# Staging of the modulation weights in the operand pool during the head, and the order of merge and head-1 jobs in the DeltaNet loop

A Trainium2 kernel in Tile, reviewed for correctness before it was run.

## The reference

~~~python
import math
import jax
import jax.numpy as jnp
from jax import lax
import numpy as np
D_MODEL = 1024
BATCH = 1
SEQ = 1024
DEPTH = 1
GRID_W = 64
CTX_LEN = 256
F_GROUPS = 4
F_GROUP_DIM = 128
F_WIDTH = F_GROUPS * F_GROUP_DIM
DN_HEADS = 8
DN_HEAD_DIM = 128
DN_WIDTH = DN_HEADS * DN_HEAD_DIM
CONV_K = 3
CHUNK = 64
N_DIR = 2
IN_SPLITS = (F_WIDTH, F_WIDTH, 3 * DN_WIDTH, DN_WIDTH, N_DIR * DN_HEADS, N_DIR * DN_HEADS, D_MODEL, D_MODEL)
IN_COLS = sum(IN_SPLITS)
IN_OFFSETS = tuple(int(o) for o in np.cumsum(IN_SPLITS)[:-1])
DEEPNORM_ALPHA = (2 * DEPTH) ** 0.25
DEEPNORM_BETA = (8 * DEPTH) ** -0.25
EPS = 1e-6
kernel_name = 'hybrid_fourier_deltanet_dit'
def layer_norm(x):
    xf = x.astype(jnp.float32)
    mu = jnp.mean(xf, axis=-1, keepdims=True)
    var = jnp.mean(jnp.square(xf - mu), axis=-1, keepdims=True)
    return ((xf - mu) * lax.rsqrt(var + EPS)).astype(x.dtype)
def l2_normalize(x):
    xf = x.astype(jnp.float32)
    return xf * lax.rsqrt(jnp.sum(xf * xf, axis=-1, keepdims=True) + EPS)
def sincos_2d(rows, cols, dim, dtype):
    quarter = dim // 4
    omega = 1.0 / (10000.0 ** (jnp.arange(quarter, dtype=jnp.float32) / quarter))
    pr = jnp.arange(rows, dtype=jnp.float32)[:, None] * omega
    pc = jnp.arange(cols, dtype=jnp.float32)[:, None] * omega
    er = jnp.concatenate([jnp.sin(pr), jnp.cos(pr)], axis=-1)
    ec = jnp.concatenate([jnp.sin(pc), jnp.cos(pc)], axis=-1)
    pe = jnp.concatenate([jnp.broadcast_to(er[:, None, :], (rows, cols, dim // 2)),
                          jnp.broadcast_to(ec[None, :, :], (rows, cols, dim // 2))], axis=-1)
    return pe.reshape(rows * cols, dim).astype(dtype)
def centred_depthwise_conv(x, w):
    n = x.shape[1]
    pad = w.shape[0] // 2
    xp = jnp.pad(x, ((0, 0), (pad, pad), (0, 0)))
    out = xp[:, 0:n] * w[0]
    for j in range(1, w.shape[0]):
        out = out + xp[:, j:j + n] * w[j]
    return out
def gated_delta_chunked(q, k, v, beta, g, s0):
    f32 = jnp.float32
    bsz, n, h, dk = q.shape
    dv = v.shape[-1]
    nc = n // CHUNK
    def to_chunks(t):
        t = t.astype(f32).reshape((bsz, nc, CHUNK) + t.shape[2:])
        return jnp.moveaxis(t, 3, 1)
    q = to_chunks(q) * (dk ** -0.5)
    k = to_chunks(k)
    v = to_chunks(v)
    beta = to_chunks(beta)
    gc = jnp.cumsum(to_chunks(g), axis=-1)
    idx = jnp.arange(CHUNK)
    tril = idx[:, None] >= idx[None, :]
    strict = idx[:, None] > idx[None, :]
    decay = jnp.exp(jnp.where(tril, gc[..., :, None] - gc[..., None, :], -jnp.inf))
    kb = k * beta[..., None]
    a_mat = jnp.where(strict, jnp.einsum('bhnid,bhnjd->bhnij', kb, k) * decay, 0.0) + jnp.eye(CHUNK, dtype=f32)
    rhs = jnp.concatenate([v * beta[..., None], kb * jnp.exp(gc)[..., None]], axis=-1)
    sol = lax.linalg.triangular_solve(a_mat, rhs, left_side=True, lower=True, unit_diagonal=True)
    u, w = sol[..., :dv], sol[..., dv:]
    qk = jnp.where(tril, jnp.einsum('bhnid,bhnjd->bhnij', q, k) * decay, 0.0)
    def step(s, xs):
        q_c, k_c, u_c, w_c, qk_c, gc_c = xs
        v_new = u_c - jnp.einsum('bhcd,bhde->bhce', w_c, s)
        o_c = (jnp.einsum('bhcd,bhde->bhce', q_c * jnp.exp(gc_c)[..., None], s)
               + jnp.einsum('bhij,bhje->bhie', qk_c, v_new))
        g_last = gc_c[..., -1]
        k_dec = k_c * jnp.exp(g_last[..., None] - gc_c)[..., None]
        s = s * jnp.exp(g_last)[..., None, None] + jnp.einsum('bhcd,bhce->bhde', k_dec, v_new)
        return s, o_c
    xs = tuple(jnp.moveaxis(t, 2, 0) for t in (q, k, u, w, qk, gc))
    s_final, o = lax.scan(step, s0.astype(f32), xs)
    o = jnp.transpose(o, (1, 0, 3, 2, 4)).reshape(bsz, n, h, dv)
    return o, s_final
def deltanet_branch(qkv, dn_gate, beta_raw, decay_raw, conv_w, a_log, dt_bias, norm_w, w_dn_out, s0_f, s0_b):
    bsz, n, _ = qkv.shape
    qkv = jax.nn.silu(centred_depthwise_conv(qkv, conv_w))
    q, k, v = jnp.split(qkv, 3, axis=-1)
    q = l2_normalize(q.reshape(bsz, n, DN_HEADS, DN_HEAD_DIM))
    k = l2_normalize(k.reshape(bsz, n, DN_HEADS, DN_HEAD_DIM))
    v = v.reshape(bsz, n, DN_HEADS, DN_HEAD_DIM)
    beta = jax.nn.sigmoid(beta_raw.astype(jnp.float32)).reshape(bsz, n, N_DIR, DN_HEADS)
    g = -jnp.exp(a_log.astype(jnp.float32)) * jax.nn.softplus(
        decay_raw.astype(jnp.float32).reshape(bsz, n, N_DIR, DN_HEADS) + dt_bias.astype(jnp.float32))
    o_f, s_f = gated_delta_chunked(q, k, v, beta[:, :, 0], g[:, :, 0], s0_f)
    flip = lambda t: jnp.flip(t, axis=1)
    o_b, s_b = gated_delta_chunked(flip(q), flip(k), flip(v), flip(beta[:, :, 1]), flip(g[:, :, 1]), s0_b)
    o = o_f + flip(o_b)
    o = o * lax.rsqrt(jnp.mean(o * o, axis=-1, keepdims=True) + EPS) * norm_w.astype(jnp.float32)
    o = o.astype(qkv.dtype).reshape(bsz, n, DN_WIDTH) * jax.nn.silu(dn_gate)
    return o @ w_dn_out, s_f, s_b
def fourier_branch(f_val, f_gate, w_fmix, w_f_out):
    bsz, n, _ = f_val.shape
    u = f_val.astype(jnp.float32).reshape(bsz, n, F_GROUPS, F_GROUP_DIM)
    mixed = jnp.fft.fft2(u, axes=(1, 3), norm='ortho').real.astype(f_val.dtype)
    mixed = jnp.einsum('bngc,gcd->bngd', mixed, w_fmix).reshape(bsz, n, F_WIDTH)
    return (mixed * jax.nn.silu(f_gate)) @ w_f_out
def merge_branches(r_f, r_d, y_f, y_d, w_out):
    return (jax.nn.sigmoid(r_f) * y_f + jax.nn.sigmoid(r_d) * y_d) @ w_out
def setup_inputs(seed: int = 0) -> dict:
    key = jax.random.key(seed)
    ks = jax.random.split(key, 17)
    f32 = jnp.float32
    def nrm(k, shape, scale):
        return jax.random.normal(k, shape, f32) * scale
    x = nrm(ks[0], (BATCH, SEQ, D_MODEL), 1.0)
    c = nrm(ks[1], (BATCH, D_MODEL), 1.0)
    ctx = nrm(ks[2], (BATCH, CTX_LEN, D_MODEL), 1.0)
    c_ctx = nrm(ks[3], (D_MODEL,), 1.0)
    w_mod = nrm(ks[4], (DEPTH, D_MODEL, 3 * D_MODEL), 0.5 * D_MODEL ** -0.5)
    b_mod = nrm(ks[5], (DEPTH, 3 * D_MODEL), 0.02)
    w_in = nrm(ks[6], (DEPTH, D_MODEL, IN_COLS), D_MODEL ** -0.5)
    conv_w = nrm(ks[7], (DEPTH, CONV_K, 3 * DN_WIDTH), CONV_K ** -0.5)
    a_log = jnp.log(jax.random.uniform(ks[8], (DEPTH, N_DIR, DN_HEADS), f32, 1.0, 16.0))
    dt = jnp.exp(jax.random.uniform(ks[9], (DEPTH, N_DIR, DN_HEADS), f32, math.log(1e-3), math.log(1e-1)))
    dt_bias = dt + jnp.log(-jnp.expm1(-dt))
    dn_norm_w = 1.0 + nrm(ks[10], (DEPTH, DN_HEAD_DIM), 0.02)
    w_dn_out = nrm(ks[11], (DEPTH, DN_WIDTH, D_MODEL), DEEPNORM_BETA * DN_WIDTH ** -0.5)
    w_fmix = nrm(ks[12], (DEPTH, F_GROUPS, F_GROUP_DIM, F_GROUP_DIM), F_GROUP_DIM ** -0.5)
    w_f_out = nrm(ks[13], (DEPTH, F_WIDTH, D_MODEL), DEEPNORM_BETA * F_WIDTH ** -0.5)
    w_out = nrm(ks[14], (DEPTH, D_MODEL, D_MODEL), DEEPNORM_BETA * D_MODEL ** -0.5)
    ln_g = 1.0 + nrm(ks[15], (DEPTH, D_MODEL), 0.02)
    ln_b = nrm(ks[16], (DEPTH, D_MODEL), 0.02)
    return {'x': x, 'c': c, 'ctx': ctx, 'c_ctx': c_ctx, 'w_mod': w_mod, 'b_mod': b_mod,
            'w_in': w_in, 'conv_w': conv_w, 'a_log': a_log, 'dt_bias': dt_bias,
            'dn_norm_w': dn_norm_w, 'w_dn_out': w_dn_out, 'w_fmix': w_fmix, 'w_f_out': w_f_out,
            'w_out': w_out, 'ln_g': ln_g, 'ln_b': ln_b}
def reference(x, c, ctx, c_ctx, w_mod, b_mod, w_in, conv_w, a_log, dt_bias, dn_norm_w,
              w_dn_out, w_fmix, w_f_out, w_out, ln_g, ln_b):
    n_lat = x.shape[1]
    rows = n_lat // GRID_W
    x = x + sincos_2d(rows, GRID_W, D_MODEL, x.dtype)[None]
    for l in range(DEPTH):
        mod_x = jax.nn.silu(c) @ w_mod[l] + b_mod[l]
        mod_c = jax.nn.silu(c_ctx) @ w_mod[l] + b_mod[l]
        shift_x, scale_x, gate_x = jnp.split(mod_x[:, None, :], 3, axis=-1)
        shift_c, scale_c, gate_c = jnp.split(mod_c, 3, axis=-1)
        h_x = layer_norm(x) * (1.0 + scale_x) + shift_x
        h_c = layer_norm(ctx) * (1.0 + scale_c) + shift_c
        p_x = jnp.split(h_x @ w_in[l], IN_OFFSETS, axis=-1)
        p_c = jnp.split(h_c @ w_in[l], IN_OFFSETS, axis=-1)
        zero_state = jnp.zeros((ctx.shape[0], DN_HEADS, DN_HEAD_DIM, DN_HEAD_DIM), jnp.float32)
        y_dn_c, s_f, s_b = deltanet_branch(p_c[2], p_c[3], p_c[4], p_c[5], conv_w[l], a_log[l], dt_bias[l],
                                           dn_norm_w[l], w_dn_out[l], zero_state, zero_state)
        y_dn_x, _, _ = deltanet_branch(p_x[2], p_x[3], p_x[4], p_x[5], conv_w[l], a_log[l], dt_bias[l],
                                       dn_norm_w[l], w_dn_out[l], s_f, s_b)
        y_f_x = fourier_branch(p_x[0], p_x[1], w_fmix[l], w_f_out[l])
        out_x = merge_branches(p_x[6], p_x[7], y_f_x, y_dn_x, w_out[l])
        x_next = layer_norm(DEEPNORM_ALPHA * x + gate_x * out_x) * ln_g[l] + ln_b[l]
        if l + 1 < DEPTH:
            y_f_c = fourier_branch(p_c[0], p_c[1], w_fmix[l], w_f_out[l])
            out_c = merge_branches(p_c[6], p_c[7], y_f_c, y_dn_c, w_out[l])
            ctx = layer_norm(DEEPNORM_ALPHA * ctx + gate_c * out_c) * ln_g[l] + ln_b[l]
        x = x_next
    return x
_drawn_inputs = setup_inputs
def setup_inputs(seed=0):
    import zlib
    import numpy as np
    out = dict(_drawn_inputs(seed))
    spreads = {}
    factors = {'ctx': 8.0,
     'c_ctx': 8.0,
     'b_mod': 8.0,
     'a_log': 8.0,
     'dt_bias': 6.395,
     'dn_norm_w': 180.849,
     'ln_g': 22.608,
     'ln_b': 23.165,
     'w_fmix': 4.782,
     'w_f_out': 4.876}
    for name, (base, spread) in spreads.items():
        noise = np.random.default_rng([zlib.crc32(name.encode()), seed]).standard_normal(out[name].shape)
        drawn = base * np.exp(spread * noise) if base else spread * noise
        out[name] = jnp.asarray(drawn.astype(out[name].dtype))
    for name, factor in factors.items():
        out[name] = (out[name] * factor).astype(out[name].dtype)
    return out
~~~

## The kernel before

This version passed the check below.

Parts that the change does not touch are left out, as marked.

~~~python
import heapq
import itertools
import sys
from contextlib import ExitStack
import numpy as np
import concourse.bass as bass
import concourse.tile as tile
from concourse import mybir
F32 = mybir.dt.float32
F32R = mybir.dt.float32r
BF16 = mybir.dt.bfloat16
I32 = mybir.dt.int32
AF = mybir.ActivationFunctionType
ALU = mybir.AluOpType
PSUM = bass.MemoryType.PSUM
DRAM = bass.MemoryType.DRAM
P = 128
D = 1024
NT = 1024
NX = 256
KT = D // P
HEADS = 8
NCH = NT // P
NXC = NX // P
NU = NCH + NXC
GROUPS = (range(0, 4), range(4, 8), range(8, NU))
TAKE = (2, 1, 1, 2, 1, 1, 2, 1, 5)
TMP, VTS, EBUFS = 3, 1, 2
ORD = (1, 2)
EARLY = 4
PLAN = ((2, 2, 1), (0, 2, 1), (0, 2, 1), (0, 2, 1))
CUTS = {6: (0, 6), 10: (6, 10)}
HALF = 2
WH = 2
WM = 6
FINE = 1
AHEAD = 4
EARLIER = (1, 2, 5, 8)
AWAY = 'q'
FROM = 3
TQ = 0
WO = 2
RAW = {2: 'wraw', 3: 'wraw', 6: 'whi', 7: 'wlo'}
OVER = 9
NORM = 'AAVVAAAVAA'
EVAC = 'AAAAAAAAAAAAAAAAAAAAAAAA'
LOS = 'PPVPPPVPVPVPVPVP'
LOW = 'VPVPVPVP'
ADDS = 'PPPPPPPP'
ORDER = 'w0 w1 x0 x3 x4 x7 x1 x2 w2 w3 Z0 w4 w5 x5 x6 w6 w7 w8 w9 B0 w10 F0 C0 C1 w11 w12 w14 w13 w15 a1 a3 m0 a0 m1 a5 a6 a7 m2 a2 a4 m3 n0 t0 m4 m5 m8 u0 n1 m6 m7 t1 t2 u1 t3 m9 d0 d1 d2 p14 p12 p13 p15 d3 m10 m11 b0 b1 k0 n2 u2 m12 m13 T0 b2 m14 m15 d4 u3 T1 d5 b3 d6 d7 c0 c2 c1 c3 b4 b5 c4 c5 c6 c7 b6 b7 l0 l1 l2 l3 l4 l5 l6 l7'
EPS = 1e-6
ALPHA = 2.0 ** 0.25
NEG = -1e30
QSCALE = 128.0 ** -0.5
BLK_FVAL, BLK_FGATE, BLK_Q, BLK_K, BLK_V, BLK_DG, BLK_RF, BLK_RD = 0, 4, 8, 16, 24, 32, 40, 48
HOP, SAME = 60, 35
HOPS = {('ACT', 'DVE'): 32, ('DVE', 'ACT'): 36, ('PE', 'ACT'): 40, ('PE', 'DVE'): 40, ('ACT', 'POOL'): 77, ('DVE', 'POOL'): 80}
SWITCH, STICK, MARGIN, LAG = 130, 4000, 500, 1.05
PASSES = 4
BANKS = dict(main=2, s=4)
class Buf:
    __slots__ = ("pool", "kw", "shape", "dtype", "n", "tag", "ops", "log", "real", "slot", "psum", "free", "loose", "gang")
    def __init__(self, pool, shape, dtype, tag, loose=False, **kw):
        self.pool, self.shape, self.dtype, self.tag, self.kw, self.loose = pool, list(shape), dtype, tag, kw, loose
        self.ops, self.log, self.real, self.slot, self.psum = [], [], None, None, pool.space == PSUM
        self.free, self.gang = int(np.prod(shape[1:])), tag == "s"
class View:
# ... lines 68 to 75 left out
    def __getitem__(self, key):
        k = key if isinstance(key, tuple) else (key,)
        if self.idx is None:
            return self._with(None, self.p, ("[]", key))
        a, b, _ = k[0].indices(self.p[1] - self.p[0])
        return self._with(self.idx[k[1:]], (self.p[0] + a, self.p[0] + b), ("[]", key))
    def rearrange(self, pattern, **sizes):
        if self.idx is None:
            return self._with(None, self.p, ("rearrange", pattern, sizes))
        left, right = (s.split() for s in pattern.replace("(", " ( ").replace(")", " ) ").split("->"))
        def groups(words):
            out, inner = [], None
            for w in words:
                if w == "(":
                    inner = []
                elif w == ")":
                    out.append(inner)
                    inner = None
                elif inner is not None:
                    inner.append(w)
                else:
# ... lines 97 to 116 left out
    def bits(self):
        if self._bits is None:
            if self.idx is None or self.buf.psum:
                self._bits = 1
            else:
                m = np.zeros(self.buf.free, bool)
                m[self.idx.reshape(-1)] = True
                self._bits = int.from_bytes(np.packbits(m).tobytes(), "big")
        return self._bits
# ... lines 126 to 135 left out
class Pool:
    def __init__(self, rec, name, bufs, space, before):
        self.rec, self.name, self.bufs, self.space, self.before = rec, name, bufs, space, before
        self.tags, self.ops, self.real, self.guard, self.kids, self.left = {}, [], None, None, [], 0
        self.up = None
    def tile(self, shape, dtype, tag=None, name=None, bufs=None, loose=False):
        tag = tag or name
        b = Buf(self, shape, dtype, tag, loose, name=name, bufs=bufs)
# ... lines 144 to 157 left out
class Recorder:
# ... lines 159 to 414 left out
    def issue(self, order):
# ... lines 416 to 428 left out
        def enter(p):
            if p.guard is None:
# ... lines 431 to 433 left out
                p.guard = tc.tile_pool(name=p.name, bufs=p.bufs, **kw)
# ... lines 435 to 439 left out
        with tc.manual_schedule():
            for i, o in enumerate(order):
                for b in o.bufs:
                    if b.real is not None:
                        continue
                    if b.psum:
                        k = b.tag, b.slot
                        if k not in banks:
                            banks[k] = b.pool.real.tile([P, 1024 if b.tag == "main" else 512], F32, tag=f"{b.tag}{b.slot}",
# ... lines 449 to 457 left out
                    b.real = b.pool.real.tile(b.shape, b.dtype, name=b.kw["name"], **kw)
# ... lines 459 to 468 left out
ENGINES = ("PE", "DVE", "ACT", "POOL", "SP")
# ... lines 470 to 522 left out
FIRST = sys._getframe().f_lineno
class Net:
# ... lines 525 to 530 left out
    def rsqrt(self, pool, x, shape, tag):
        v = self.nc.vector
        y = pool.tile(shape, F32, tag=tag + "y", name=tag + "y")
        t = pool.tile(shape, F32, tag=tag + "t", name=tag + "t")
# ... lines 535 to 542 left out
        return y
    def split(self, x, hi, lo, eng=None):
        self.nc.scalar.copy(out=hi, in_=x)
        (eng or self.nc.gpsimd).tensor_tensor(out=lo, in0=x, in1=hi.bitcast(F32), op=ALU.subtract)
    def split2(self, x, hi, lo, n):
        for c, e in ((slice(0, n // 2), self.nc.gpsimd), (slice(n // 2, n), self.nc.vector)):
            self.split(x[:, c], hi[:, c], lo[:, c], e)
    def operand(self, part):
        return [self.hpool.tile([P, NT], F32R, tag=f"{part}{k}", name=f"{part}{k}") for k in range(KT)]
# ... lines 552 to 554 left out
    def mm3(self, ps, lh, ll, rh, rl, first, last):
        mm = self.nc.tensor.matmul
        mm(ps, lhsT=lh, rhs=rh, start=first, stop=False)
        mm(ps, lhsT=lh, rhs=rl, start=False, stop=False)
        mm(ps, lhsT=ll, rhs=rh, start=False, stop=last)
    def constants(self):
        nc, a = self.nc, self.a
# ... lines 562 to 570 left out
        self.cst = c.tile([P, a["cst"].shape[1]], F32, name="cst")
        nc.scalar.dma_start(out=self.cst, in_=a["cst"])
        (self.ident, self.nw, self.cw, self.cc, self.bm) = parts(self.cst, (
            (P, None, {}), (1, None, {}), (72, "p (b t) -> p b t", dict(t=3)), (2 * KT, "p (k s) -> p k s", dict(s=2)),
            (2 * KT, None, {})))
        self.cst0 = self.start.tile([P, a["cst0"].shape[1]], F32, name="cst0")
        (mask, self.tri, self.last, self.dft, self.alog, self.dtb) = parts(self.cst0, (
            (2 * P, *di), (2 * P, *di), (2 * P, *di), (2 * P, *di), (16, None, {}), (16, None, {})))
        self.fold = c.tile([P, 32], F32, name="fold")
        nc.gpsimd.tensor_tensor(out=self.fold, in0=self.ident[:, 0:32], in1=self.ident[:, 32:64], op=ALU.add)
        for b in (64, 96):
            nc.gpsimd.tensor_tensor(out=self.fold, in0=self.fold, in1=self.ident[:, b:b + 32], op=ALU.add)
        self.mask = c.tile([P, 2, P], F32, name="mask")
        self.mask_f = mask
# ... lines 585 to 587 left out
    def main(self):
        return self.ps_main.tile([P, NT], F32, tag="main", name="main")
    def s(self):
        ps = self.ps_s.tile([P, 512], F32, tag="s", name="s")
        ps.buf.gang = bool(self.nc.marks)
        return ps
    def raw(self, shape, name):
        return self.wp.tile(shape, F32, tag="wraw", name=name)
    def weight(self, src, k=KT):
        raw = self.raw([P, KT, P], "wraw")
        hi = self.wp.tile([P, KT, P], F32R, tag="whi", name="whi")
        lo = self.wp.tile([P, KT, P], F32R, tag="wlo", name="wlo")
        self.nc.sync.dma_start(out=raw[:, :k], in_=src)
        for i in range(2):
            c = slice(k // 2 * i, k // 2 * (i + 1))
            self.split(raw[:, c], hi[:, c], lo[:, c], self.nc.vector if self.both and i else self.nc.gpsimd)
        return hi, lo
    def latent(self, src, rhs, k, done):
# ... lines 606 to 615 left out
    def win(self, blk, done):
        return self.latent(self.a["win"][blk], (self.hh, self.hl), KT, done)
    def winx(self, blk, done):
        def job():
# ... lines 620 to 626 left out
    def drain(*parts):
        for part in parts:
            for _ in part:
                pass
    def pe_add(self, x, rows, ec, eng=None):
        self.nc.vector.tensor_tensor(out=x[:, 0:512], in0=rows, in1=x[:, 0:512], op=ALU.add)
        (eng or self.nc.gpsimd).tensor_tensor(out=x[:, 512:], in0=x[:, 512:], in1=ec, op=ALU.add)
    def head(self, first):
        nc, a = self.nc, self.a
        v, act, gp = nc.vector, nc.scalar, nc.gpsimd
        hp = self.hpool
        self.hh, self.hl = [], []
        self.xh = self.start.tile([P, KT, NX], F32R, name="xh")
        self.xl = self.start.tile([P, KT, NX], F32R, name="xl")
        with ExitStack() as es:
            sp = self.pool("ln", 1, es)
            xT = [sp.tile([P, NT], F32, name=f"t{k}") for k in range(KT)]
            def tiles(k, src):
                x = sp.tile([P, D], F32, tag="x", name=f"x{k}", bufs=8)
                nc.sync.dma_start(out=x, in_=src)
                return x
            er = sp.tile([P, 512], F32, tag="wmod", name="er", bufs=WM)[:80]
            er3 = sp.tile([80, 512], BF16, name="er3")
            pick = sp.tile([80, 16], BF16, name="pick")
            ec = sp.tile([P, 512], F32, name="ec")
            nc.scalar.dma_start(out=er, in_=a["er3"])
            nc.scalar.dma_start(out=ec, in_=a["ec"])
            act.copy(out=er3, in_=er)
            for r, n in ((0, 32), (32, 32), (64, 16)):
                v.tensor_copy(out=pick[r:r + n], in_=self.ident[r:r + n, r:r + 16])
            xs, xc, wm, ws = {}, {}, {}, []
            wbd = self.start.tile([P, KT, 64], F32R, name="wbd2")
            def load(what, i):
# ... lines 660 to 663 left out
                elif what == "w":
                    g, part = divmod(i, 4)
                    for kt in (2 * part, 2 * part + 1):
                        w = wm[g, kt] = sp.tile([P, 512], F32, tag="wmod", name="wmod", bufs=WM)
                        nc.sync.dma_start(out=w, in_=a["wm"][g][:, kt])
                elif what == "b":
                    raw = self.raw([P, KT, P], "wbd")[:, :, :32]
                    nc.sync.dma_start(out=raw, in_=a["wbd"])
                    self.split(raw, wbd[:, :, :32], wbd[:, :, 32:])
                elif what == "f":
                    ws.extend(self.weight(a["win"][first]))
                else:
                    nc.sync.dma_start(out=self.cst0, in_=a["cst0"])
            def parted(i):
                g, part = divmod(i, 4)
                for kt in (2 * part, 2 * part + 1):
                    t = f"{'hl'[kt // 4]}{4 + kt % 4}"
                    pool, tag, bufs = (hp, t, 1) if g == OVER else (sp, "x", 8)
                    w2 = pool.tile([P, 2, 512], F32R, tag=tag, name="wmod2" if pool is sp else t, bufs=bufs)
                    self.split(wm[g, kt], w2[:, 0], w2[:, 1], {"V": v, "P": gp}[LOW[kt]])
                    wm[g, kt] = w2
            t = sp.tile([P, KT, 2], F32, name="silt")
            cs = sp.tile([P, KT, 2], F32, name="cs")
            act.activation(out=t, in_=self.cc, func=AF.Tanh, scale=0.5)
            v.scalar_tensor_tensor(out=cs, in0=t, scalar=1.0, in1=self.cc, op0=ALU.add, op1=ALU.mult)
            v.tensor_scalar(out=cs, in0=cs, scalar1=0.5, scalar2=None, op0=ALU.mult)
            cs4 = sp.tile([P, KT, 4], F32R, name="cs4")
            act.copy(out=cs4[:, :, 0:2], in_=cs)
            v.tensor_tensor(out=cs4[:, :, 2:4], in0=cs, in1=cs4[:, :, 0:2].bitcast(F32), op=ALU.subtract)
            add4 = sp.tile([4, 2], F32, name="add4")
            v.tensor_tensor(out=add4, in0=self.ident[0:4, 0:2], in1=self.ident[0:4, 2:4], op=ALU.add)
            def add(i):
                ps = self.s()
                for r in range(2):
                    n = 2 * i + r
                    nc.tensor.matmul(ps[64 * r:64 * r + 64], lhsT=pick[:, n:n + 1].to_broadcast([80, 64]),
                                     rhs=er3, start=True, stop=True)
                self.pe_add(xs[i], ps, ec, {"V": v, "P": gp}[ADDS[i]])
            def normalise(xs):
                m = len(xs)
                st = sp.tile([P, m, 2, 6], F32, tag=f"st{m}", name="st", bufs=2)
                mv = sp.tile([P, m, 2], F32, tag=f"mv{m}", name="mv", bufs=2)
                for i, x in enumerate(xs):
                    for s in range(2):
                        v.bn_stats(out=st[:, i, s, :], in_=x[:, 512 * s:512 * s + 512])
                    v.bn_aggr(out=mv[:, i, :], in_=st[:, i])
                ve = sp.tile([P, m], F32, tag=f"ve{m}", name="ve", bufs=2)
                v.tensor_scalar(out=ve, in0=mv[:, :, 1], scalar1=EPS, scalar2=None, op0=ALU.add)
                rs = self.rsqrt(sp, ve, [P, m], f"lnr{m}")
                nb = sp.tile([P, m], F32, tag=f"nb{m}", name="nb", bufs=2)
                v.scalar_tensor_tensor(out=nb, in0=mv[:, :, 0], scalar=-1.0, in1=rs, op0=ALU.mult, op1=ALU.mult)
                for i, x in enumerate(xs):
                    if NORM[(len(xs) == 2) * 8 + len(done) * 4 % 8 + i] == "V":
                        v.tensor_scalar(out=x, in0=x, scalar1=mv[:, i, 0:1], scalar2=rs[:, i:i + 1],
                                        op0=ALU.subtract, op1=ALU.mult)
                    else:
                        act.activation(out=x, in_=x, func=AF.Identity, scale=rs[:, i:i + 1], bias=nb[:, i:i + 1])
# ... lines 721 to 723 left out
            def transposed(xs, dst, half):
                for kt in range(4 * half, 4 * half + 4):
                    ps = self.s()[:, :len(xs) * P]
                    for i, x in enumerate(xs):
                        nc.tensor.transpose(out=ps[:, i * P:(i + 1) * P], in_=x[:, kt * P:(kt + 1) * P],
                                            identity=self.ident)
                    if next(evac) == "A":
                        act.copy(out=dst[kt], in_=ps)
                    else:
                        v.tensor_copy(out=dst[kt], in_=ps)
            mod = sp.tile([P, 4, 2, 2, 2], F32, name="mod")
            row = {}
            def modulation(i):
                g, part = divmod(i, 4)
                if not part:
                    row[g] = self.main() if g < 2 else self.s()
                for kt in (2 * part, 2 * part + 1):
                    st, sp_ = kt == 0, kt == KT - 1
                    w = wm[g, kt]
                    if g < FROM:
                        nc.tensor.matmul(row[g][0:2, :512], lhsT=cs[:, kt], rhs=w, start=st, stop=sp_)
                    else:
                        nc.tensor.matmul(row[g][0:4, :512], lhsT=cs4[:, kt], rhs=w[:, 0], start=st, stop=False)
                        nc.tensor.matmul(row[g][0:4, :512], lhsT=cs4[:, kt], rhs=w[:, 1], start=False, stop=sp_)
            def turned(g):
                n = 2 if g < FROM else 4
                r = sp.tile([4, 512], F32, tag="mrow", name="mrow")[:n]
                act.copy(out=r, in_=row[g][0:n, :512])
                pt = self.s()[:, :8]
                for i in range(4):
                    nc.tensor.matmul(pt[:, 2 * i:2 * i + 2], lhsT=r[:, i * P:(i + 1) * P],
                                     rhs=add4 if n == 4 else self.ident[:2, :2], start=True, stop=True)
                m = mod[:, g]
                flat = m.rearrange("p k t s -> p (k t) s")
                v.tensor_tensor(out=flat, in0=pt.rearrange("p (q s) -> p q s", s=2),
                                in1=self.bm[:, 4 * g:4 * g + 4].unsqueeze(2).to_broadcast([P, 4, 2]), op=ALU.add)
                v.tensor_scalar(out=m[:, :, 1], in0=m[:, :, 1], scalar1=1.0, scalar2=None, op0=ALU.add)
            def modulate(kt, s=0):
# ... lines 762 to 764 left out
                else:
                    for n, o in ("h", self.hh), ("l", self.hl):
                        o.append(hp.tile([P, NT], F32R, tag=f"{n}{kt}", name=f"{n}{kt}"))
                    x, hi, lo = xT[kt], self.hh[kt], self.hl[kt]
                v.tensor_scalar(out=x, in0=x, scalar1=m[:, kt % 2, 1, s:s + 1], scalar2=m[:, kt % 2, 0, s:s + 1],
                                op0=ALU.mult, op1=ALU.add)
                self.split(x, hi, lo, {"V": v, "P": gp}[LOS[kt + 8 * s]])
            def narrow(ps, h, l, kt):
                if kt:
                    nc.tensor.matmul(ps[:32], lhsT=wbd[:, kt, :32], rhs=l, start=False, stop=False)
                nc.tensor.matmul(ps[:64], lhsT=wbd[:, kt], rhs=h, start=kt == 0, stop=kt == KT - 1)
                if not kt:
                    nc.tensor.matmul(ps[:32], lhsT=wbd[:, kt, :32], rhs=l, start=False, stop=False)
            out = []
            def begin(kt):
                if not kt:
                    out.extend(self.main() for _ in range(2))
                for half in range(2):
                    c = slice(512 * half, 512 * half + 512)
                    narrow(out[0][:, c], self.hh[kt][:, c], self.hl[kt][:, c], kt)
                for half in range(2):
                    c = slice(512 * half, 512 * half + 512)
                    self.mm3(out[1][:, c], ws[0][:, kt], ws[1][:, kt], self.hh[kt][:, c], self.hl[kt][:, c],
                             kt == 0, kt == KT - 1)
            cT = []
            def context(half):
                if not half:
                    two = [sp.tile([P, 4, NX], F32, tag="cT", name="cT", bufs=2) for _ in range(2)]
                    cT.extend(t[:, k] for t in two for k in range(4))
                transposed([xc[0], xc[1]], cT, half)
            def last(kt):
# ... lines 796 to 798 left out
            tok = lambda q: [xs[i] for i in range(4 * q, 4 * q + 4)]
            ops = dict(
                x=lambda i: load("x", i), w=lambda i: load("w", i), C=lambda i: load("c", i), B=lambda i: load("b", i),
                F=lambda i: load("f", i), Z=lambda i: load("z", i), a=add, p=parted, m=modulation, u=turned,
                n=lambda i: normalise(tok(i) if i < 2 else [xc[0], xc[1]]),
                t=lambda i: transposed(tok(i // 2), [x[:, 512 * (i // 2):512 * (i // 2) + 512] for x in xT], i % 2),
                T=context, d=modulate, c=lambda i: modulate(i, 1), b=begin, l=last,
                k=lambda i: gp.tensor_copy(out=self.mask, in_=self.mask_f))
            for o in ORDER.split():
                ops[o[0]](int(o[1:]))
        return out
    def tables(self, bd, sp):
        nc = self.nc
        v, act, gp = nc.vector, nc.scalar, nc.gpsimd
        NC = NCH + NXC
        g = self.gpool
        pt = self.s()[:, :NC * 32]
        both = sp.tile([64, 32], F32, name="both")
        v.tensor_tensor(out=both, in0=self.ident[:64, :32], in1=self.ident[:64, 32:64], op=ALU.add)
        for c in range(NC):
            nc.tensor.matmul(pt[:, c * 32:(c + 1) * 32], lhsT=bd[:, c * P:(c + 1) * P], rhs=both, start=True, stop=True)
        raw = pt.rearrange("p (c x) -> p x c", x=32)
        yield
        sh = [P, 16, NC]
        t = lambda nm: sp.tile(sh, F32, name=nm)
        keep = lambda nm: g.tile(sh, F32, name=nm)
# ... lines 825 to 843 left out
        ea = sp.tile([P, 16], F32, name="ea")
# ... lines 845 to 849 left out
        for dst, src, lhs in ((G, z, self.tri), (Gl, G, self.last)):
            for d in range(2):
                pg = self.s()[:, :8 * NC].rearrange("p (h c) -> p h c", c=NC)
                nc.tensor.matmul(pg, lhsT=lhs[:, d], rhs=src[:, 8 * d:8 * d + 8], start=True, stop=True)
                v.tensor_copy(out=dst[:, 8 * d:8 * d + 8], in_=pg)
            yield
# ... lines 856 to 858 left out
        v.tensor_scalar(out=self.nG, in0=G, scalar1=-1.0, scalar2=None, op0=ALU.mult)
        v.tensor_tensor(out=Gl, in0=Gl, in1=G, op=ALU.subtract)
        act.activation(out=self.edl, in_=Gl, func=AF.Exp)
        rows = sp.tile([16, NC * P], F32, tag="ff", name="rows")
        for c0 in range(0, NC, 4):
            n = min(4, NC - c0)
            pr = self.s()[:16, :n * P]
            for c in range(n):
                nc.tensor.transpose(out=pr[:, c * P:(c + 1) * P], in_=G[:, :, c0 + c], identity=self.ident)
            act.copy(out=rows[:, c0 * P:(c0 + n) * P], in_=pr)
        nc.sync.dma_start(out=self.gr, in_=rows)
    def conv(self, pool, ps, blk, dst, n, bufs, view=None, parts=1, away=False):
        flat = view is None
        view = view or (lambda x: x)
        v, act = self.nc.vector, self.nc.scalar
        w = lambda i: self.cw[:, blk:blk + 1, i]
        x = pool.tile([P, n], F32, tag="tmp", name="cv", bufs=bufs)
# ... lines 876 to 890 left out
    def silu2(self, pool, ps, tag, bufs):
        v, act = self.nc.vector, self.nc.scalar
        t = pool.tile([P, NT], F32, tag=tag, name="silu2", bufs=bufs)
# ... lines 894 to 896 left out
    def context_jobs(self, pool):
        jobs = []
        for h in range(HEADS):
            for i, blk in enumerate((BLK_K, BLK_V)):
                def done(ps, h=h, i=i, blk=blk):
                    o = pool.tile([P, NX], F32, tag="cx", name="cx", bufs=2)
# ... lines 903 to 906 left out
    def tok(self, src, units):
        ps = self.s()
        for i, u in enumerate(units):
            self.nc.tensor.transpose(out=ps[:, i * P:(i + 1) * P], in_=src(u), identity=self.ident)
        return ps
    def norms(self, ps, units, ss):
        for i, u in enumerate(units):
            junk = self.dn.tile([P, P], F32, tag="junk", name="junk", loose=True)
            self.nc.scalar.activation(out=junk, in_=ps[:, i * P:(i + 1) * P], func=AF.Square, accum_out=ss[:, u:u + 1])
    def qkv_jobs(self, h, G):
# ... lines 917 to 919 left out
        def begin():
            G.kq = dn.tile([P, NCH, 2, P], F32, tag="kq", name="kq", bufs=2)
            G.x = dn.tile([P, 2, NX], F32, tag="kvx", name="kvx", bufs=2)
# ... lines 923 to 925 left out
            G.ss = dn.tile([P, NU], F32, tag="ss", name="ss", bufs=1)
            G.vt = dn.tile([P, NU, P], F32, tag="vt", name="vt", bufs=VTS)
            G.small = lambda nm, shape, bufs=2: dn.tile(shape, F32, tag=nm, name=nm, bufs=bufs)
# ... lines 929 to 931 left out
        def k_tok():
            G.ktok = dn.tile([P, NU, P], F32, tag="ktok", name="ktok", bufs=2)
# ... lines 934 to 942 left out
        def q_tok():
            sq = dn.tile([P, NT], F32, tag="tmp", name="sq", bufs=TMP)
            act.activation(out=ch(sq), in_=G.kq[:, :, 1], func=AF.Square)
            part = dn.tile([P, NT // 32], F32, tag="part", name="part")
# ... lines 947 to 968 left out
        def v_done(ps):
            G.vT = dn.tile([P, NT], F32, tag="tmp", name="vT", bufs=TMP)
# ... lines 971 to 980 left out
    def solve(self, h, G):
# ... lines 982 to 984 left out
        zp = G.zp = dn.tile([P, 2, NU + NCH, P], F32, tag="zp", name="zp", bufs=2)
        for p in range(NU // 2):
            u0 = 2 * p
            us = range(u0, u0 + 2)
            W = 2 if u0 < NCH else 1
# ... lines 990 to 1003 left out
    def decays(self, h, p):
        nc = self.nc
        e = self.E[h, p] = self.dn.tile([P, 2, 2, P], F32, tag="E", name="E", bufs=EBUFS)
# ... lines 1007 to 1020 left out
    def inverse(self, G):
# ... lines 1022 to 1025 left out
        Q = [slice(32 * b, 32 * b + 32) for b in range(4)]
        H = [slice(0, 64), slice(64, 128)]
        blk = lambda d, r, c: zp[r, d, :NU, c]
        X = self.share.tile([P, 32, 32], F32, tag="s0", name="X")
        turned = C.rearrange("p u c -> p c u")
        v.transpose(out=X, in_=turned)
        for l in range(30, 0, -1):
            sets = []
            for par in range(2):
                c0 = l + 1 + (l + 1 + par) % 2
                w = len(range(c0, 32, 2))
                if w:
                    B = dn.tile([P, 128], F32, tag="B", name="B", bufs=2)[:, :w * l].rearrange("p (c r) -> p c r", r=l)
# ... lines 1039 to 1046 left out
        Ct = dn.tile([P, 2 * NU, 32], F32, tag="Ct", name="Ct")
        flat = lambda x: x.rearrange("p u i -> p (u i)")
        v.transpose(out=flat(Ct), in_=flat(C[:, :2 * NU]))
        V = lambda d, r, u: C[r, u] if d == 0 else Ct[r, NU + u]
        Vt = lambda d, r, u: Ct[r, u] if d == 0 else C[r, NU + u]
        T = self.T64
# ... lines 1053 to 1057 left out
        Y = self.share.tile([P, 32, 32], F32, tag="s0", name="Y")[:, :NU]
# ... lines 1059 to 1075 left out
        for us in (range(0, 8), range(8, NU)):
            n, u0 = len(us), us[0]
            y1, y2 = self.s()[:, :64 * n], self.s()[:, :64 * n]
            Y = self.share.tile([P, 32, 32], F32, tag="s0", name="Y")[:, :16].rearrange("p (u a) i -> p u (a i)", a=2)[:, :n]
# ... lines 1080 to 1091 left out
    def scan(self, h, G):
# ... lines 1093 to 1097 left out
        acc = G.acc = dn.tile([P, NCH, P], F32, tag="acc", name="acc")
        S = [dn.tile([P, P], F32, tag=f"S{d}", name=f"S{d}") for d in range(2)]
        G.so = G.small("so", [P, NCH])
        seen = set()
        for t in range(NU):
            us = [(NCH + t, NU - 1 - t) if t < NXC else (t - NXC, NU - 1 - t)][0]
            new, last = t == 0, t == NU - 1
            R = {}
            for d, u in enumerate(us):
# ... lines 1107 to 1111 left out
                R[d] = dn.tile([P, P], F32, tag="R", name="R", bufs=3)
# ... lines 1113 to 1121 left out
            for d, u in enumerate(us):
                ps = self.s()[:, :P]
                mm(ps, lhsT=zp[:, d, u], rhs=R[d], start=True, stop=True)
                if not last:
                    y[d] = dn.tile([P, P], F32, tag="y", name="y", bufs=3)
# ... lines 1127 to 1157 left out
    def square(self, G, u):
        junk = self.dn.tile([P, P], F32, tag="junk", name="junk", loose=True)
# ... lines 1160 to 1185 left out
    def fourier_jobs(self, sp, ctx):
        nc, a = self.nc, self.a
        v, act, gp = nc.vector, nc.scalar, nc.gpsimd
        tab = sp.tile([P, 1537], F32, name="tab")
        nc.scalar.dma_start(out=tab, in_=a["ftab"])
        row = sp.tile([1, 129], F32, name="frow")
        nc.scalar.dma_start(out=row, in_=a["frow"])
        wf = sp.tile([P, 4, P], F32, tag="fxe", name="wfm")
        nc.scalar.dma_start(out=wf, in_=a["wfm"])
        cwg = sp.tile([P, 4, 2, P], F32, name="cwg")
        fh, fl = ([sp.tile([P, NT], F32R, name=f"f{n}{g}") for g in range(4)] for n in "hl")
# ... lines 1197 to 1203 left out
        def fold(g, ps):
            u = sp.tile([P, NT], F32, tag="fu", name="fu", bufs=1)
            act.copy(out=u, in_=ps)
            xe = sp.tile([P, 513], F32, tag="fxe", name="fxe")
            xo = sp.tile([P, 512], F32, tag="fxo", name="fxo")
# ... lines 1209 to 1213 left out
            e = sp.tile([P, 2, 257], F32, tag="fe", name="fe")
# ... lines 1215 to 1217 left out
            f = sp.tile([P, 1025], F32, tag="ff", name="ff")
# ... lines 1219 to 1229 left out
        def channels(g):
            f = fs.pop(g)
            ab = sp.tile([P, 8, P], F32, tag="fab", name="fab")
# ... lines 1233 to 1238 left out
            arow = sp.tile([1, P], F32, tag="arow", name="arow")
# ... lines 1240 to 1243 left out
        def positions(g):
            ab, arow = fs.pop(g)
            y = sp.tile([P, NT], F32, tag="fy", name="fy")
            cos = (((0, 0, 129),), ((1, 129, 128),), ((4, 513, 256), (5, 769, 256)))
            sin = (((2, 257, 128),), ((3, 385, 128),), ((6, 1025, 256), (7, 1281, 256)))
            for c, (first, step) in enumerate(((0, 4), (2, 4), (1, 2))):
# ... lines 1250 to 1260 left out
                qs = sp.tile([P, 256], F32, tag="fq", name="fq")[:, :n]
# ... lines 1262 to 1272 left out
        def out(nb, ps):
            t = sp.tile([P, NT], F32, tag="fg", name="yf", bufs=2)
# ... lines 1275 to 1294 left out
    def merge_jobs(self, n):
        v, act = self.nc.vector, self.nc.scalar
        def rf(ps):
            t = self.dn.tile([P, NT], F32, tag="tmp", name="rf", bufs=TMP)
            y = self.dn.tile([P, NT], F32, tag="tmp", name="rfy", bufs=TMP)
# ... lines 1300 to 1303 left out
        def rd(ps):
            t = self.dn.tile([P, NT], F32, tag="tmp", name="rd", bufs=TMP)
# ... lines 1306 to 1308 left out
    def gate_rows(self, sp):
        nc, a = self.nc, self.a
        v, act = nc.vector, nc.scalar
        t = sp.tile([P, KT], F32, name="gt")
        acc = sp.tile([P, D], F32, name="gacc2")
        ones = sp.tile([P, 1], F32, name="ones")
# ... lines 1315 to 1326 left out
        brow = sp.tile([1, D], F32, tag="fy", name="brow")
# ... lines 1328 to 1352 left out
    def tail(self):
# ... lines 1354 to 1356 left out
        with ExitStack() as es:
# ... lines 1358 to 1364 left out
            zh = [sp.tile([P, NT], F32R, name=f"zh{k}") for k in range(KT)]
            zl = [sp.tile([P, NT], F32R, name=f"zl{k}") for k in range(KT)]
# ... lines 1367 to 1377 left out
            gx = sp.tile([P, D], F32, name="gx")
# ... lines 1379 to 1390 left out
            lng = sp.tile([P, D], F32, name="lng")
            lnb = sp.tile([P, D], F32, name="lnb")
            nc.scalar.dma_start(out=lng, in_=a["lng"].partition_broadcast(P))
            nc.scalar.dma_start(out=lnb, in_=a["lnb"].partition_broadcast(P))
            ec = sp.tile([P, 512], F32, name="ec")
# ... lines 1396 to 1398 left out
            def source(i):
                x = token(a["x"][i])
                rows = sp.tile([P, 512], F32, tag="rows", name="rows", bufs=2)
                for r in range(2):
                    nc.scalar.dma_start(out=rows[64 * r:64 * r + 64], in_=a["er"][2 * i + r].partition_broadcast(64))
                self.pe_add(x, rows, ec)
                if i < 2 or i + 1 == NCH:
# ... lines 1406 to 1409 left out
            def product(i, piece, kt):
                tk = slice(i * P, (i + 1) * P)
                c, ps = piece
                self.mm3(ps, zh[kt][:, tk], zl[kt][:, tk], wh[kt][:, c], wl[kt][:, c], kt == 0, kt == KT - 1)
            two = [source(i) for i in range(2)]
            for kt in range(KT):
                for i in range(2):
                    for piece in two[i][1]:
                        product(i, piece, kt)
            for i in range(NCH):
                last = i + 1 == NCH
                if i < 2:
                    x, pieces = two[i]
                else:
                    x, pieces = source(i)
# ... lines 1425 to 1428 left out
                st = sp.tile([P, 4, 6], F32, tag="st", name="st", bufs=2)
                mv = sp.tile([P, 2], F32, tag="mv", name="mv", bufs=2)
                parts = [slice(n, n + 256) for n in range(0, D, 256)] if last else halves
                for c, ps in pieces:
                    v.scalar_tensor_tensor(out=y[:, c], in0=x[:, c], scalar=ALPHA, in1=ps, op0=ALU.mult, op1=ALU.add)
                    for n, r in enumerate(parts):
                        if c.start <= r.start < c.stop:
                            v.bn_stats(out=st[:, n], in_=y[:, r])
                v.bn_aggr(out=mv, in_=st[:, :len(parts)])
                ve = sp.tile([P, 1], F32, tag="ve", name="ve", bufs=2)
                v.tensor_scalar(out=ve, in0=mv[:, 1:2], scalar1=EPS, scalar2=None, op0=ALU.add)
                rs = self.rsqrt(sp, ve, [P, 1], "fin")
                for c in halves:
                    v.scalar_tensor_tensor(out=y[:, c], in0=y[:, c], scalar=mv[:, 0:1], in1=lng[:, c],
                                           op0=ALU.subtract, op1=ALU.mult)
                for c in thirds if last else halves:
                    v.scalar_tensor_tensor(out=y[:, c], in0=y[:, c], scalar=rs, in1=lnb[:, c],
                                           op0=ALU.mult, op1=ALU.add)
                    nc.sync.dma_start(out=self.out[i][:, c], in_=y[:, c])
    def _load(self, pool, tag, src, bufs):
        t = pool.tile([P, D], F32, tag=tag, name=tag, bufs=bufs)
        self.nc.sync.dma_start(out=t, in_=src)
        return t
    def run(self):
        dram = self.pool("scratch", 1, space=DRAM)
        scratch = lambda nm, n, sh=(P, NT): [dram.tile(list(sh), F32, name=f"{nm}{i}") for i in range(n)]
        self.og, self.yf, self.td, self.af = scratch("og", 8), scratch("yf", 8), scratch("td", 8), scratch("af", 8)
        self.kvx = scratch("kvx", 8, (P, 2, NX))
        self.gx = dram.tile([P, D], F32, name="gx")
        self.gr = dram.tile([16, NU * P], F32, name="gr")
        self.both, self.turn = True, False
        self.psums()
        self.cpool = self.pool("const")
# ... lines 1462 to 1464 left out
        with ExitStack() as es:
            self.start = self.pool("start", 1, es)
            self.nc.inorder = True
            self.constants()
            pbd, pfg, pbx = self.head(BLK_FGATE)
            self.nc.inorder = False
            with ExitStack() as e2:
                sp = self.pool("four", 1, e2)
                jobs, gate = self.fourier_jobs(sp, iter(self.context_jobs(sp)))
                bd = sp.tile([64, NU * P], F32, tag="ff", name="bd")
                self.nc.scalar.copy(out=bd[:, :NT], in_=pbd[:64])
                gate(0, pfg)
                self.nc.scalar.copy(out=bd[:, NT:], in_=pbx[:64])
                self.drain(self.tables(bd, sp))
                for job in jobs:
                    job()
            self.both = False
        self.share = self.pool("share")
        with ExitStack() as es:
            self.dn = self.pool("dn", 1, es)
            self.nc.marks.append(len(self.nc.ops))
            self.T64 = self.dn.tile([P, NU, 64], F32, name="T64")
            self.nc.gpsimd.memset(self.T64, 0.0)
            self.C = self.share.tile([P, 32, 32], F32, tag="s1", name="C")
# ... lines 1489 to 1491 left out
            self.E = {}
            def early(h):
                (jk, jq, _), (tk, tq, _) = parts[h]
                for job in (jk, tk, jq, tq):
                    job()
            parts = [self.qkv_jobs(h, Gs[h]) for h in range(HEADS)]
            early(0)
            self.solve(0, Gs[0])
            for n in range(HEADS + 1):
                for _ in range(TAKE[n]):
                    merges.pop(0)()
                if n:
                    self.gate_job(n - 1, Gs[n - 1])()
                    self.scan(n - 1, Gs[n - 1])
                if n + 1 < HEADS:
                    if n:
                        parts[n][0][2]()
                        parts[n][1][2]()
                    early(n + 1)
                    if not n:
                        parts[n][0][2]()
                        parts[n][1][2]()
                elif n < HEADS:
# ... lines 1515 to 1531 left out
def constants():
    f = np.float32
    i = np.arange(P)
    ident = np.eye(P, dtype=f)
    le = (i[:, None] <= i[None, :])
    tri = np.concatenate([le, le.T], 1).astype(f)
# ... lines 1538 to 1543 left out
    dft = np.concatenate([np.cos(ang) * sc, np.sin(ang) * sc], 1).astype(f)
    cst = ident
    cst0 = np.concatenate([mask, tri, last.reshape(P, -1), dft], 1)
    n, m = np.arange(257), np.arange(129)
# ... lines 1548 to 1562 left out
    return cst, cst0, er3, ftab, frow, enc(16), np.tile(enc(64), (2, 1))
def pack(x, c, ctx, c_ctx, w_mod, b_mod, w_in, conv_w, a_log, dt_bias, dn_norm_w,
         w_dn_out, w_fmix, w_f_out, w_out, ln_g, ln_b):
    f = np.float32
    ar = lambda v: np.asarray(v, f)
    cst, cst0, er3, ftab, frow, er, ec = constants()
    cols = lambda v: ar(v).reshape(KT, P).T
    blocks = lambda w, k: np.ascontiguousarray(ar(w).reshape(k, P, -1, P).transpose(2, 1, 0, 3))
    wi = ar(w_in)[0]
    wp = np.concatenate([wi[:, :5120], wi[:, 5152:]], 1)
    wm, bm = ar(w_mod)[0], ar(b_mod)[0]
    order = [s * KT + k for k in range(KT) for s in range(2)]
    wmg = wm[:, :2 * D].reshape(KT, P, 16, P)[:, :, order].reshape(KT, P, 4, 512).transpose(2, 1, 0, 3)
    bmc = bm[:2 * D].reshape(16, P).T[:, order]
    cw = ar(conv_w)[0].reshape(3, 24, P).transpose(2, 1, 0).reshape(P, 72)
# ... lines 1578 to 1580 left out
    r = dict(
        x=ar(x).reshape(8, P, D), ctx=ar(ctx).reshape(NXC, P, D), cst=cst, cst0=cst0, er3=er3, er=er, ec=ec, ftab=ftab, frow=frow,
        wm=wmg, wg=wm[:, 2 * D:].reshape(KT, P, D), bg=bm[2 * D:].reshape(1, D),
        win=blocks(wp, KT), wbd=wi[:, 5120:5152].reshape(KT, P, 32).transpose(1, 0, 2), wfm=ar(w_fmix)[0].transpose(1, 0, 2),
        wdo=blocks(ar(w_dn_out)[0], KT), wfo=blocks(ar(w_f_out)[0], 4), wo=ar(w_out)[0].reshape(KT, P, D),
        lng=ar(ln_g).reshape(D), lnb=ar(ln_b).reshape(D))
    return {k: np.ascontiguousarray(v, dtype=f) for k, v in r.items()}
def kernel(**inputs):
    import concourse.bacc as bacc
    from concourse.bass_utils import run_bass_kernel_spmd
    arrays = pack(**inputs)
    nc = bacc.Bacc("TRN2", target_bir_lowering=False, num_devices=1)
    a = {k: nc.dram_tensor("in_" + k, v.shape, F32, kind="ExternalInput").ap() for k, v in arrays.items()}
    out = nc.dram_tensor("out_x", (NCH, P, D), F32, kind="ExternalOutput").ap()
# ... lines 1595 to 1599 left out
~~~

## The change

The head now streams each pair of modulation-weight slices straight into the slots that will later hold the operand tiles `h0..h7` and `l0..l7`, so all sixteen loads can run without waiting for a small ring of staging buffers. Each slot is read by its modulation matmuls and then taken over by the matching operand tile. The split F32R path for the last modulation group is dropped, so all four groups use plain fp32 matmuls, and token and context tiles get slots of their own. In the DeltaNet loop, head 1's key and query work moves ahead of the first merge jobs, and one merge moves from step 6 to step 0.

~~~diff
--- before.py
+++ after.py
@@ -23,32 +23,28 @@
 NCH = NT // P
 NXC = NX // P
 NU = NCH + NXC
 GROUPS = (range(0, 4), range(4, 8), range(8, NU))
-TAKE = (2, 1, 1, 2, 1, 1, 2, 1, 5)
+TAKE = (3, 1, 1, 2, 1, 1, 1, 1, 5)
 TMP, VTS, EBUFS = 3, 1, 2
 ORD = (1, 2)
 EARLY = 4
 PLAN = ((2, 2, 1), (0, 2, 1), (0, 2, 1), (0, 2, 1))
 CUTS = {6: (0, 6), 10: (6, 10)}
 HALF = 2
 WH = 2
-WM = 6
 FINE = 1
 AHEAD = 4
 EARLIER = (1, 2, 5, 8)
 AWAY = 'q'
-FROM = 3
 TQ = 0
 WO = 2
 RAW = {2: 'wraw', 3: 'wraw', 6: 'whi', 7: 'wlo'}
-OVER = 9
 NORM = 'AAVVAAAVAA'
 EVAC = 'AAAAAAAAAAAAAAAAAAAAAAAA'
 LOS = 'PPVPPPVPVPVPVPVP'
-LOW = 'VPVPVPVP'
 ADDS = 'PPPPPPPP'
-ORDER = 'w0 w1 x0 x3 x4 x7 x1 x2 w2 w3 Z0 w4 w5 x5 x6 w6 w7 w8 w9 B0 w10 F0 C0 C1 w11 w12 w14 w13 w15 a1 a3 m0 a0 m1 a5 a6 a7 m2 a2 a4 m3 n0 t0 m4 m5 m8 u0 n1 m6 m7 t1 t2 u1 t3 m9 d0 d1 d2 p14 p12 p13 p15 d3 m10 m11 b0 b1 k0 n2 u2 m12 m13 T0 b2 m14 m15 d4 u3 T1 d5 b3 d6 d7 c0 c2 c1 c3 b4 b5 c4 c5 c6 c7 b6 b7 l0 l1 l2 l3 l4 l5 l6 l7'
+ORDER = 'w0 w1 x0 x3 x4 x7 x1 x2 w2 w3 Z0 w4 w5 x5 x6 w6 w7 w8 w9 B0 w10 F0 C0 C1 w11 w12 w14 w13 w15 a1 a3 m0 a0 m1 a5 a6 a7 m2 a2 a4 m3 n0 t0 m4 m5 m8 u0 n1 m6 m7 t1 t2 u1 t3 m9 d0 d1 d2 d3 m10 m11 b0 b1 k0 n2 u2 m12 m13 T0 b2 m14 m15 d4 u3 T1 d5 b3 d6 d7 c0 c2 c1 c3 b4 b5 c4 c5 c6 c7 b6 b7 l0 l1 l2 l3 l4 l5 l6 l7'
 EPS = 1e-6
 ALPHA = 2.0 ** 0.25
 NEG = -1e30
 QSCALE = 128.0 ** -0.5
@@ -641,12 +637,12 @@
         with ExitStack() as es:
             sp = self.pool("ln", 1, es)
             xT = [sp.tile([P, NT], F32, name=f"t{k}") for k in range(KT)]
             def tiles(k, src):
-                x = sp.tile([P, D], F32, tag="x", name=f"x{k}", bufs=8)
+                x = sp.tile([P, D], F32, name=f"x{k}")
                 nc.sync.dma_start(out=x, in_=src)
                 return x
-            er = sp.tile([P, 512], F32, tag="wmod", name="er", bufs=WM)[:80]
+            er = sp.tile([P, 512], F32, name="er")[:80]
             er3 = sp.tile([80, 512], BF16, name="er3")
             pick = sp.tile([80, 16], BF16, name="pick")
             ec = sp.tile([P, 512], F32, name="ec")
             nc.scalar.dma_start(out=er, in_=a["er3"])
@@ -663,9 +659,12 @@
                     xc[i] = tiles(f"c{i}", a["ctx"][i])
                 elif what == "w":
                     g, part = divmod(i, 4)
                     for kt in (2 * part, 2 * part + 1):
-                        w = wm[g, kt] = sp.tile([P, 512], F32, tag="wmod", name="wmod", bufs=WM)
+                        if not kt % 2:
+                            t = "hl"[part % 2] + str(2 * g + part // 2)
+                            two = hp.tile([P, 2, 512], F32, tag=t, name=t)
+                        w = wm[g, kt] = two[:, kt % 2]
                         nc.sync.dma_start(out=w, in_=a["wm"][g][:, kt])
                 elif what == "b":
                     raw = self.raw([P, KT, P], "wbd")[:, :, :32]
                     nc.sync.dma_start(out=raw, in_=a["wbd"])
@@ -673,26 +672,13 @@
                 elif what == "f":
                     ws.extend(self.weight(a["win"][first]))
                 else:
                     nc.sync.dma_start(out=self.cst0, in_=a["cst0"])
-            def parted(i):
-                g, part = divmod(i, 4)
-                for kt in (2 * part, 2 * part + 1):
-                    t = f"{'hl'[kt // 4]}{4 + kt % 4}"
-                    pool, tag, bufs = (hp, t, 1) if g == OVER else (sp, "x", 8)
-                    w2 = pool.tile([P, 2, 512], F32R, tag=tag, name="wmod2" if pool is sp else t, bufs=bufs)
-                    self.split(wm[g, kt], w2[:, 0], w2[:, 1], {"V": v, "P": gp}[LOW[kt]])
-                    wm[g, kt] = w2
             t = sp.tile([P, KT, 2], F32, name="silt")
             cs = sp.tile([P, KT, 2], F32, name="cs")
             act.activation(out=t, in_=self.cc, func=AF.Tanh, scale=0.5)
             v.scalar_tensor_tensor(out=cs, in0=t, scalar=1.0, in1=self.cc, op0=ALU.add, op1=ALU.mult)
             v.tensor_scalar(out=cs, in0=cs, scalar1=0.5, scalar2=None, op0=ALU.mult)
-            cs4 = sp.tile([P, KT, 4], F32R, name="cs4")
-            act.copy(out=cs4[:, :, 0:2], in_=cs)
-            v.tensor_tensor(out=cs4[:, :, 2:4], in0=cs, in1=cs4[:, :, 0:2].bitcast(F32), op=ALU.subtract)
-            add4 = sp.tile([4, 2], F32, name="add4")
-            v.tensor_tensor(out=add4, in0=self.ident[0:4, 0:2], in1=self.ident[0:4, 2:4], op=ALU.add)
             def add(i):
                 ps = self.s()
                 for r in range(2):
                     n = 2 * i + r
@@ -739,21 +725,16 @@
                     row[g] = self.main() if g < 2 else self.s()
                 for kt in (2 * part, 2 * part + 1):
                     st, sp_ = kt == 0, kt == KT - 1
                     w = wm[g, kt]
-                    if g < FROM:
-                        nc.tensor.matmul(row[g][0:2, :512], lhsT=cs[:, kt], rhs=w, start=st, stop=sp_)
-                    else:
-                        nc.tensor.matmul(row[g][0:4, :512], lhsT=cs4[:, kt], rhs=w[:, 0], start=st, stop=False)
-                        nc.tensor.matmul(row[g][0:4, :512], lhsT=cs4[:, kt], rhs=w[:, 1], start=False, stop=sp_)
+                    nc.tensor.matmul(row[g][0:2, :512], lhsT=cs[:, kt], rhs=w, start=st, stop=sp_)
             def turned(g):
-                n = 2 if g < FROM else 4
-                r = sp.tile([4, 512], F32, tag="mrow", name="mrow")[:n]
-                act.copy(out=r, in_=row[g][0:n, :512])
+                r = sp.tile([2, 512], F32, tag="mrow", name="mrow")
+                act.copy(out=r, in_=row[g][0:2, :512])
                 pt = self.s()[:, :8]
                 for i in range(4):
                     nc.tensor.matmul(pt[:, 2 * i:2 * i + 2], lhsT=r[:, i * P:(i + 1) * P],
-                                     rhs=add4 if n == 4 else self.ident[:2, :2], start=True, stop=True)
+                                     rhs=self.ident[:2, :2], start=True, stop=True)
                 m = mod[:, g]
                 flat = m.rearrange("p k t s -> p (k t) s")
                 v.tensor_tensor(out=flat, in0=pt.rearrange("p (q s) -> p q s", s=2),
                                 in1=self.bm[:, 4 * g:4 * g + 4].unsqueeze(2).to_broadcast([P, 4, 2]), op=ALU.add)
@@ -798,9 +779,9 @@
                 narrow(out[2], self.xh[:, kt], self.xl[:, kt], kt)
             tok = lambda q: [xs[i] for i in range(4 * q, 4 * q + 4)]
             ops = dict(
                 x=lambda i: load("x", i), w=lambda i: load("w", i), C=lambda i: load("c", i), B=lambda i: load("b", i),
-                F=lambda i: load("f", i), Z=lambda i: load("z", i), a=add, p=parted, m=modulation, u=turned,
+                F=lambda i: load("f", i), Z=lambda i: load("z", i), a=add, m=modulation, u=turned,
                 n=lambda i: normalise(tok(i) if i < 2 else [xc[0], xc[1]]),
                 t=lambda i: transposed(tok(i // 2), [x[:, 512 * (i // 2):512 * (i // 2) + 512] for x in xT], i % 2),
                 T=context, d=modulate, c=lambda i: modulate(i, 1), b=begin, l=last,
                 k=lambda i: gp.tensor_copy(out=self.mask, in_=self.mask_f))
@@ -1497,8 +1478,10 @@
             parts = [self.qkv_jobs(h, Gs[h]) for h in range(HEADS)]
             early(0)
             self.solve(0, Gs[0])
             for n in range(HEADS + 1):
+                if not n:
+                    early(1)
                 for _ in range(TAKE[n]):
                     merges.pop(0)()
                 if n:
                     self.gate_job(n - 1, Gs[n - 1])()
@@ -1506,10 +1489,11 @@
                 if n + 1 < HEADS:
                     if n:
                         parts[n][0][2]()
                         parts[n][1][2]()
-                    early(n + 1)
-                    if not n:
+                    if n:
+                        early(n + 1)
+                    else:
                         parts[n][0][2]()
                         parts[n][1][2]()
                 elif n < HEADS:
                     parts[n][0][2]()
~~~

## The check

The check is the build for the chip, then a run in the instruction-level simulator with its race detector on. The run must end, and the outputs must be finite and agree with the reference within bounds. The ways it can end:

A. it passes
B. a data race: two accesses to the same memory (SBUF, PSUM or DRAM) that nothing orders, a PSUM bank conflict among them
C. a semaphore race: a wait that different increments can meet, or an increment or clear that is not ordered with a wait and can change what the wait sees
D. deadlock or hang: instructions wait on each other for ever, whether the build finds the cycle, the simulator stops, or the run times out
E. NaN or inf turns up in an output or on the way
F. wrong values: finite, but they differ from the reference by more than the check allows
G. a read of memory that was never written or still holds another tile's data, or an access out of bounds
H. the build refuses the kernel: no space, an operand or instruction that the hardware rules do not allow, or a check of the builder such as low-precision accumulation
I. the chip stops the program with an error

## The review, before the run

**Slot handover in `hpool` (most at risk).** `t = "hl"[part % 2] + str(2 * g + part // 2)` gives parts 0 to 3 of group g the tags h(2g), l(2g), h(2g+1), l(2g+1). Sixteen loads therefore use sixteen distinct tags, each once. `ORDER` contains w0 to w15 exactly once, so no load waits for a slot.

The second generation is made in `modulate(kt)`, which takes h(kt) and l(kt). Those slots held slices of group kt // 2, whose modulation this step applies.
- d0 and d1 follow u0, which follows m0..m3.
- d2 and d3 follow u1, which follows m4..m7.
- d4 follows u2, which follows m8..m11. d5, d6 and d7 follow u3, which follows m12..m15.

Every reader of the old tile thus precedes the first writer of the new one, both in program order and through data (matmul, `turned`, `mod`, `modulate`). ACT writes `hi` and POOL or DVE writes `lo` only after the slot release, and the PE never waits on those writes to finish its m steps. No cycle found.

**Tile shape and dtype.** `[P, 2, 512]` F32 and `[P, NT]` F32R are both 4 KiB per partition. The passing version already mixed F32 and F32R under tag "x", so a tag with both dtypes is not new.

**Reads of `two`.** The even kt always comes first in the pair, so `two` is bound before use. Each half is filled by its own DMA before the matmul that reads it. `t` and `two` are locals of `load` and do not clobber the outer `t`.

**SBUF space in "ln".** Token tiles go from 8 slots to 10 (8 + 2 context), +8 KiB. `er` gets its own 2 KiB. The six `wmod` slots go away, −12 KiB. `cs4` and `add4` go too. The net is about 2 KiB less. `hpool` keeps sixteen 4 KiB tags, and it was already live beside "ln" because `modulate` wrote there.

**SP queue.** More DMAs are in flight without slot waits. The old order already had over eight outstanding, and tile-generated semaphores cover them. C0 and C1 no longer wait for a token tile, which removes a wait.

**PSUM.** `row[g]` is unchanged: main for g < 2, s for the rest. Rows 0 and 1 are read out by u0 and u1 before b0 asks for both mains. Rows 2 and 3 each hold one s bank, as before. The Trainium skill's PSUM page makes an accumulation start clear the bits of the whole bank in the quadrants written. Each open row has its own bank, and `start` fires only at kt == 0, with m12..m15 in order, so no group is cut.

**Group 3 numerics.** It now runs `lhsT=cs[:, kt], rhs=w` in fp32, like groups 0 to 2. `turned` uses 2 rows with `self.ident[:2, :2]`, which matches `r` of shape [2, 512]. This does not lose accuracy.

**Removed names.** `WM`, `FROM`, `OVER`, `LOW`, `parted`, `cs4` and `add4` have no visible user left. `ORDER` has no p step, and the dict has no p key. Only a use in an unseen line could break this.

**DeltaNet loop.** Old `TAKE` sums to 2+1+1+2+1+1+2+1+5 = 16 and the new one to 3+1+1+2+1+1+1+1+5 = 16, so `merges.pop(0)` runs as often as before. At n = 0, `early(1)` moves before the merges but still follows `solve(0)` and still precedes head 0's v jobs. The single-buffered `ss` and `vt` tags therefore see the same order of heads. `kq`, `x` and `ktok` have two slots for heads 0 and 1. Merge tiles share only `tmp` (three slots), the weight slots and PSUM with `early(1)`. Nothing visible in `early(1)` needs a merge result. `early` runs once per head, because n = 0 now takes the `else` branch.

**Least trust.** The second generation of each `hpool` tag under the recorder's own ordering and `manual_schedule` deserves the least, since its slot code is not shown. Other single-slot tags (`mrow`, `part`, `acc`) already rely on it.

Chances: A 0.90, B 0.01, C 0.01, D 0.03, E 0.005, F 0.015, G 0.01, H 0.015, I 0.005.

Forecast: A.

## The result

The version passed the check. It also gave the right result on a Trainium2 chip.

## Why

The check passed and the chip result was right. No run with a part left out is shown, so each reason below is read from the code.

**Two generations in one `hpool` slot.** `t = "hl"[part % 2] + str(2 * g + part // 2)` sends the four parts of group g to h(2g), l(2g), h(2g+1), l(2g+1). The sixteen w steps get sixteen tags, so no load waits for a slot. The second tile of tags h(kt) and l(kt) is made in `modulate(kt)`, and the old one held slices of group `kt // 2`. `ORDER` has m0 to m3 and u0 before d0 and d1, and m4 to m7 and u1 before d2 and d3. It has m8 to m11 and u2 before d4 and d5, and m12 to m15 and u3 before d6 and d7.

The data order agrees. `modulate` scales by the group's `mod`, which `turned(g)` makes from a row that needed all eight slices. A slot is therefore free, or sure to become free, before its new writer comes.

**PE order.** The head is recorded with `self.nc.inorder = True`. In `ORDER`, b0 and b1 stand before m12, and b2 before m14. These b steps read what d0, d1 and d2 wrote. If that flag keeps the PE to code order, as its name says (the recorder's code is left out), late m steps do stand behind `modulate` writes. There is no cycle, because d0 to d2 take slots of groups 0 and 1, and all readers of those slots (m0 to m7) come earlier on the PE.

A slip in the tag formula could break this. Suppose it counted groups backwards, with `2 * (3 - g)`. In code order d0 comes first, then b0, then m12. The tile that d0 writes would wait for slot h0, held by a group 3 slice until m12. But if the PE keeps that order, m12 is behind b0 there, and b0 reads d0's result. In that order it would be a deadlock (not run).

**Contents of each half.** `if not kt % 2:` makes a new pair at the even slice, and `two[:, kt % 2]` gives each DMA its own half. The first kt of each part is `2 * part`, always even, so `two` is bound and both halves are written before their matmuls. Making the tile on every kt would have put two tiles under one tag for each part (not run).

**Dropped split.** Group 3 now takes `lhsT=cs[:, kt], rhs=w` into `row[g][0:2, :512]`. `turned` copies two rows and uses `self.ident[:2, :2]`. All three places changed together. Keeping the four-row copy would have read rows that no matmul of the group wrote, and keeping `add4` alone would have set its four rows against the two rows of `r` (not run). `start=st` is true only at kt == 0, and each open row has a PSUM tile of its own.

**Space.** The ten `x{k}` tiles cost 8 KiB more per partition than eight slots, and `er` costs 2 KiB. The six `wmod` slots gave back 12 KiB. The `ln` pool became slightly smaller, and `hpool` kept its tags and sizes.

**DeltaNet loop.** Both `TAKE` tuples sum to 16. `early(1)` still runs once, after `solve(0)` and before head 0's v jobs. The new `if n:` in front of `early(n + 1)` keeps it from running for head 1 a second time at n = 0; without it, head 1's jobs would have been recorded again (not run).

**Not settled.** The recorder's slot and ordering code, the merge jobs' reads and much of the jobs that `early` calls are left out. The passing run vouches for them without showing by what means.

## On a chip

A simulator pass alone leaves open the real timing between engines: the Trainium skill's page on PSUM says the chip does not stall two engines that meet in one bank and quadrant but raises an error and can corrupt data. Here the chip run gave the right result, which answers that for this run; the dependencies in the code are the ground for expecting it again.

## The review in hindsight

The forecast was right. The step that decided it was matching each tag from the new formula to the `modulate` step that takes it over, then finding in `ORDER` that every m step of that group comes earlier. The space count and the two `TAKE` sums closed the other main doubts.

One step is flawed: "the PE never waits on those writes to finish its m steps". In `ORDER`, b0 and b1 come before m12, and b2 before m14, and they read what d0 to d2 wrote. If `inorder` keeps the PE to code order, as its name says, the PE does wait on those writes before its last m steps. The conclusion "No cycle found" still holds, but for another reason: those writes need only slots of groups 0 and 1, whose readers m0 to m7 are earlier on the PE. Listing the b steps among the m steps would have shown this.

The line on the SP queue, "already had over eight outstanding", counts issued loads; nothing shown tells how many were in flight at once.

## What to carry to other kernels

When a later tile takes over a staging tile's slot, map each tag to its old readers and its new writer, and place both in code order. Then look on each in-order engine for work that needs the new tile but stands before a reader of an old one: it is safe only if no reader of the slots it depends on waits behind it. When a special path is removed, check that row counts, operand shapes and step lists changed in every place that used it.
